# A change to a kernel

A Trainium2 kernel in Tile. Each change is traced through the code before it is run; then its result is given, and at the end why.

## The inputs

From the reference program:

~~~python
D_MODEL = 2048
BATCH = 1
SEQ = 256
DEPTH = 2
N_META = 16
GRID_W = 64
GLA_HEADS = 4
GLA_DK = 128
GLA_DV = 256
GLA_RANK = 16
GLA_TAU = 16.0
GLA_CHUNK = 64
NA_HEADS = 16
NA_DH = 64
NA_WIN_H = 8
NA_WIN_W = 16
NA_QB = 16
NA_KB = 32
D_FF = 4 * D_MODEL
DEEPNORM_ALPHA = (2 * DEPTH) ** 0.25
DEEPNORM_BETA = (8 * DEPTH) ** -0.25
LN_EPS = 1e-5
MIX_WIDTH = GLA_HEADS * GLA_DV + NA_HEADS * NA_DH
PROJ_SIZES = (GLA_HEADS * GLA_DK, GLA_HEADS * GLA_DK, GLA_HEADS * GLA_DV, GLA_HEADS * GLA_DV,
              2 * GLA_RANK, NA_HEADS * NA_DH, NA_HEADS * NA_DH, NA_HEADS * NA_DH)
kernel_name = "hybrid_gla_natten_deepnorm_encoder"
_drawn_inputs = setup_inputs
def setup_inputs(seed: int = 0) -> dict:
    key = jax.random.key(seed)
    ks = jax.random.split(key, 14)
    nrm = jax.random.normal
    f32 = jnp.float32
    p_total = sum(PROJ_SIZES)
    return {
        "x": nrm(ks[0], (BATCH, SEQ, D_MODEL), f32),
        "meta": nrm(ks[1], (N_META, D_MODEL), f32),
        "w_in": nrm(ks[2], (DEPTH, D_MODEL, p_total), f32) * D_MODEL ** -0.5,
        "gla_w_up": nrm(ks[3], (DEPTH, 2, GLA_RANK, GLA_HEADS * GLA_DK), f32) * GLA_RANK ** -0.5,
        "gla_b_up": 0.1 * nrm(ks[4], (DEPTH, 2, GLA_HEADS * GLA_DK), f32),
        "gla_norm_w": 1.0 + 0.02 * nrm(ks[5], (DEPTH, GLA_DV), f32),
        "na_rel_bias": 0.1 * nrm(ks[6], (DEPTH, NA_HEADS, 2 * NA_WIN_H - 1, 2 * NA_WIN_W - 1), f32),
        "w_out": nrm(ks[7], (DEPTH, MIX_WIDTH, D_MODEL), f32) * (MIX_WIDTH ** -0.5 * DEEPNORM_BETA),
        "ln1_w": 1.0 + 0.02 * nrm(ks[8], (DEPTH, D_MODEL), f32),
        "ln1_b": 0.02 * nrm(ks[9], (DEPTH, D_MODEL), f32),
        "w_ff1": nrm(ks[10], (DEPTH, D_MODEL, D_FF), f32) * D_MODEL ** -0.5,
        "w_ff2": nrm(ks[11], (DEPTH, D_FF, D_MODEL), f32) * (D_FF ** -0.5 * DEEPNORM_BETA),
        "ln2_w": 1.0 + 0.02 * nrm(ks[12], (DEPTH, D_MODEL), f32),
        "ln2_b": 0.02 * nrm(ks[13], (DEPTH, D_MODEL), f32),
    }
def setup_inputs(seed=0):
    import zlib
    import numpy as np
    out = dict(_drawn_inputs(seed))
    spreads = {}
    factors = {'gla_b_up': 6.293, 'gla_norm_w': 8.0, 'na_rel_bias': 8.0}
    for name, (base, spread) in spreads.items():
        noise = np.random.default_rng([zlib.crc32(name.encode()), seed]).standard_normal(out[name].shape)
        drawn = base * np.exp(spread * noise) if base else spread * noise
        out[name] = __import__('jax').numpy.asarray(drawn.astype(out[name].dtype))
    for name, factor in factors.items():
        out[name] = (out[name] * factor).astype(out[name].dtype)
    return out
~~~

## The kernel

This version passes the check below.

~~~python
from collections import deque
from contextlib import ExitStack
import concourse.bass as bass
import concourse.tile as tile
from concourse import mybir
F32 = mybir.dt.float32
F32R = mybir.dt.float32r
U8 = mybir.dt.uint8
AF = mybir.ActivationFunctionType
ALU = mybir.AluOpType
PSUM = bass.MemoryType.PSUM
P = 128
D = 2048
DC = D // P
T = 256
NM = 16
L = T + NM
DEPTH = 2
ROWS, GW = 4, 64
GH, GDK, GDV = 4, 128, 256
NAH, NAD = 16, 64
WIN_H, WIN_W = 8, 16
FFC = 64
WB = 1024
LRK = 98
KORDER = list(range(8, 16)) + list(range(8))
NK2 = 48
NKEY = P + NK2
ALPHA = (2 * DEPTH) ** 0.25
EPS = 1e-5
TAU = 16.0
NEG = -1e30
class Trunk:
    def __init__(self, ctx, tc, ins, out):
        self.ctx, self.tc, self.nc = ctx, tc, tc.nc
        self.i, self.out = ins, out
        self.bg, self.fg, self.credit = deque(), deque(), 0
        self.x = [None] * DC
        pool = lambda name, **k: ctx.enter_context(tc.tile_pool(name=name, **k))
        self.cp = pool("const", bufs=1)
        self.xp = pool("xhl", bufs=1)
        self.yp = pool("yhl", bufs=1)
        self.wp = pool("wst", bufs=3)
        self.pm = pool("pm", bufs=4, space=PSUM)
        self.pb = pool("pb", bufs=4, space=PSUM)
    def bank(self):
        return self.pb.tile([P, 512], F32, name="bg", tag="bg")
    def consts(self):
        nc, c = self.nc, self.cp
        t = lambda n, s, d=F32: c.tile(s, d, name=n, tag=n)
        self.vec = t("vec", [P, DEPTH, 66])
        nc.sync.dma_start(self.vec, self.i["vec"].rearrange("l p v -> p l v"))
        self.ident = t("ident", [P, P])
        nc.sync.dma_start(self.ident, self.i["ident"])
        self.sel = t("sel", [LRK, 2])
        nc.sync.dma_start(self.sel, self.i["sel"])
        self.qmask = t("qmask", [NM, NK2])
        nc.sync.dma_start(self.qmask, self.i["qmask"])
        self.mask = t("mask", [P, 7, P], U8)
        raw = self.wp.tile([P, WB], F32, name="raw", tag="raw")[:, :7 * P].rearrange("p (l c) -> p l c", l=7)
        nc.sync.dma_start(raw, self.i["mask"])
        nc.gpsimd.tensor_copy(self.mask, raw)
        self.ones = {}
        for n in (GDV, 4 * P, D):
            self.ones[n] = t(f"ones{n}", [P, P])
            nc.gpsimd.memset(self.ones[n], 1.0 / n)
        self.eps = t("eps", [P, 1])
        nc.gpsimd.memset(self.eps, EPS)
        self.one = t("one", [P, 1])
        nc.gpsimd.memset(self.one, 1.0)
    @staticmethod
    def step(q, n):
        while n > 0 and q:
            try:
                next(q[0])
                n -= 1
            except StopIteration:
                q.popleft()
    def pump(self, fg, bg):
        self.step(self.fg, fg)
        self.credit += bg
        while self.credit >= 1:
            self.step(self.bg, 1)
            self.credit -= 1
    def drain(self):
        while self.bg or self.fg:
            self.step(self.bg, 1)
            self.step(self.fg, 1)
    def weights(self, ap, parts=1):
        nc = self.nc
        size = ap.shape[-1]
        raw, wh, wl = (self.wp.tile([P, WB], d, name=nm, tag=nm)[:, :size]
                       for nm, d in (("raw", F32), ("wh", F32R), ("wl", F32R)))
        for p in range(parts):
            c = slice(p * size // parts, (p + 1) * size // parts)
            nc.sync.dma_start(raw[:, c], ap[:, c])
            nc.scalar.copy(wh[:, c], raw[:, c])
            nc.vector.tensor_tensor(wl[:, c], raw[:, c], wh[:, c].bitcast(F32), ALU.subtract)
        return wh, wl
    def three(self, o, wh, wl, c, xh, xl, n, first, last):
        mm = self.nc.tensor.matmul
        mm(o, lhsT=wh[:, c:c + P], rhs=xh[:, :n], start=first, stop=False)
        mm(o, lhsT=wh[:, c:c + P], rhs=xl[:, :n], start=False, stop=False)
        mm(o, lhsT=wl[:, c:c + P], rhs=xh[:, :n], start=False, stop=last)
    def by_k(self, w, acts, n, evict, before=None):
        ps = [self.pm.tile([P, 512], F32, name="mm", tag="mm") for _ in range(4)]
        nk = len(acts)
        for k in range(nk):
            if k % 2 == 0:
                if before:
                    before(k)
                with self.behind(before == self.apply and k == 0):
                    wh, wl = self.weights(w[k // 2], 2 if before == self.load_x and k < 4 else 1)
            for p, (a, b) in enumerate(((wh, 0), (wl, 0), (wh, 1))):
                for m in range(4):
                    c = (k % 2) * 512 + m * P
                    self.nc.tensor.matmul(ps[m][:, :n], lhsT=a[:, c:c + P], rhs=acts[k][b][:, :n],
                                          start=k + p == 0, stop=k == nk - 1 and p == 2)
        for m in range(4):
            evict(m, ps[m][:, :n])
    def behind(self, on):
        s = ExitStack()
        if on:
            for ins in self.norm["steps"]:
                s.enter_context(self.tc.issue_after(ins))
        return s
    def by_m(self, w, acts, ns, evict, pump=(0, 0)):
        nk = len(acts)
        per = nk // 8
        for m, n in enumerate(ns):
            ps = self.pm.tile([P, 512], F32, name="mm", tag="mm")
            for k in range(nk):
                if k % 8 == 0:
                    wh, wl = self.weights(w[m * per + k // 8])
                self.three(ps[:, :n], wh, wl, (k % 8) * P, *acts[k], n, k == 0, k == nk - 1)
                if k % 8 == 7 and k < nk - 1:
                    self.pump(*pump)
            evict(m, ps[:, :n])
            self.pump(*pump)
    def split(self, src, hi, lo):
        self.nc.scalar.copy(hi, src)
        self.nc.vector.tensor_tensor(lo, src, hi.bitcast(F32), ALU.subtract)
    def pair(self, pool, name, c):
        return tuple(pool.tile([P, L], F32R, name=f"{name}{s}{c}", tag=f"{name}{s}{c}") for s in "hl")
    def layer(self, l):
        nc, tc = self.nc, self.tc
        self.l = l
        self.full = l + 1 < DEPTH
        self.n = n = L if self.full else T
        win = self.i["win"][l]
        with ExitStack() as actx:
            pool = lambda name, **k: actx.enter_context(tc.tile_pool(name=name, **k))
            a = pool("att", bufs=1)
            t = lambda nm, s: a.tile(s, F32, name=nm, tag=nm)
            self.qk = [t(f"qk{h}", [P, 2, L]) for h in range(GH)]
            self.be = [t(f"be{h}", [P, 2, L]) for h in range(GH)]
            self.on = [t(f"on{c}", [P, L]) for c in range(8)]
            self.vt = a
            self.V = [t(f"V{i}", [P if i < 2 else NM, GH * GDV]) for i in range(3)]
            self.y = [None] * DC
            with tc.tile_pool(name="early", bufs=1) as self.ep:
                before = self.load_x if l == 0 else self.apply
                self.by_k(win[0], self.x, n, self.ev_q, before=before)
                self.gate_weights()
                if l == 0:
                    self.consts()
                self.fg.append(self.gates())
                self.by_m(win[1], self.x, [L] * 4, self.ev_k, pump=(1, 0))
                self.by_m(win[2], self.x, [L] * 4, lambda m, ps: self.ev_v(m, ps), pump=(1, 0))
                self.drain()
            self.a2 = pool("att2", bufs=2)
            for h in range(GH):
                self.bg.append(self.gla_head(h))
            self.by_m(win[3], self.x, [L] * 4, lambda m, ps: self.ev_v(4 + m, ps), pump=(1, 0.9))
            for g in range(6):
                ns = [n if (4 * g + m) % 3 == 0 else L for m in range(4)]
                self.by_m(win[4 + g], self.x, ns, lambda m, ps: self.ev_na(4 * g + m, ps), pump=(1, 0.9))
            for g in range(2):
                self.by_m(win[10 + g], self.x, [n] * 4, lambda m, ps: self.ev_r(4 * g + m, ps), pump=(2, 2))
            self.drain()
        self.tail([self.y[c] for c in KORDER])
    def load_x(self, k):
        nc = self.nc
        raw = self.ep.tile([P, 2, L], F32, name="xraw", tag="xraw", bufs=3)
        nc.sync.dma_start(raw, self.i["xT"][:, k:k + 2, :])
        for c in range(2):
            self.x[k + c] = h, lo = self.pair(self.xp, "x", k + c)
            self.split(raw[:, c, :], h, lo)
    def gate_weights(self):
        nc, l, e = self.nc, self.l, self.ep
        self.wraw = e.tile([LRK, 2, GH * GDK], F32, name="wraw", tag="wraw")
        self.traw = e.tile([P, 2, 3, L], F32, name="traw", tag="traw")
        nc.sync.dma_start(self.wraw, self.i["wup"][l])
        nc.sync.dma_start(self.traw, self.i["tri"])
    def gates(self):
        nc, e = self.nc, self.ep
        wh, wl = self.weights(self.i["wlr"][self.l])
        tri = e.tile([P, 2, 3, L], F32R, name="tri", tag="tri")
        nc.scalar.copy(tri, self.traw)
        yield
        uh = e.tile([LRK, 2, GH * GDK], F32R, name="uph", tag="uph")
        up = e.tile([LRK, 2, GH * GDK], F32R, name="up", tag="up")
        nc.scalar.copy(uh, self.wraw)
        nc.vector.tensor_scalar(self.wraw, self.wraw, self.sel[:, 0:1], None, ALU.mult)
        nc.vector.scalar_tensor_tensor(up, uh.bitcast(F32), self.sel[:, 1:2], self.wraw, ALU.mult, ALU.add)
        ps = self.bank()
        o = ps[:32, :L]
        for k in range(DC):
            xh, xl = self.x[k]
            nc.tensor.matmul(o, lhsT=wh[:, k * 32:k * 32 + 32], rhs=xh, start=k == 0, stop=False)
            nc.tensor.matmul(o, lhsT=wh[:, k * 32:k * 32 + 32], rhs=xl, start=False, stop=False)
            nc.tensor.matmul(o, lhsT=wl[:, k * 32:k * 32 + 32], rhs=xh, start=False, stop=k == DC - 1)
        lr = e.tile([LRK, L], F32R, name="lr", tag="lr")
        nc.gpsimd.memset(lr[96:LRK, :].bitcast(F32), 1.0)
        nc.scalar.copy(lr[0:32, :], o)
        nc.scalar.copy(lr[64:96, :], o)
        nc.vector.tensor_tensor(lr[32:64, :], o, lr[0:32, :].bitcast(F32), ALU.subtract)
        yield
        g = {}
        for d in range(2):
            for i in range(3):
                n = P if i < 2 else NM
                z = self.bank()[:n, :]
                nc.tensor.matmul(z, lhsT=lr[:, i * P:i * P + n], rhs=up[:, d, :], start=True, stop=True)
                t = e.tile([P, 512], F32, name="gt", tag="gt", bufs=2)[:n]
                g[d, i] = tuple(e.tile([P, 512], F32R, name=f"g{s}{d}{i}", tag=f"g{s}{d}{i}")[:n] for s in "hl")
                nc.scalar.activation(t, z, AF.Abs)
                nc.scalar.activation(t, t, AF.Exp, scale=-1.0)
                nc.scalar.activation(t, t, AF.Ln, bias=self.one[:n, :])
                nc.vector.scalar_tensor_tensor(t, z, 0.0, t, ALU.min, ALU.subtract)
                self.split(t, *g[d, i])
                yield
        for h in range(GH):
            c = slice(h * GDK, h * GDK + GDK)
            for d in range(2):
                ps = self.bank()[:, :L]
                for i in range(3):
                    n = P if i < 2 else NM
                    for s in range(2):
                        nc.tensor.matmul(ps, lhsT=g[d, i][s][:, c], rhs=tri[:n, d, i, :],
                                         start=i + s == 0, stop=i + s == 3)
                (nc.scalar.copy if d else nc.vector.tensor_copy)(self.be[h][:, d, :], ps)
            yield
    def ev_q(self, m, ps):
        self.nc.scalar.mul(self.qk[m][:, 0, :self.n], ps, GDK ** -0.5)
    def ev_k(self, m, ps):
        self.nc.scalar.copy(self.qk[m][:, 1, :], ps)
    def ev_v(self, c, ps):
        vt = self.vt.tile([P, L], F32, name="gvt", tag="gvt", bufs=2)
        self.nc.scalar.copy(vt, ps)
        self.fg.append(self.v_rows(c, vt))
    def v_rows(self, c, vt):
        nc, pt = self.nc, self.bank()
        for i in range(3):
            n = P if i < 2 else NM
            nc.tensor.transpose(pt[:n, i * P:i * P + P], vt[:, i * P:i * P + n], self.ident)
        for i in range(3):
            n = P if i < 2 else NM
            nc.vector.tensor_copy(self.V[i][:, c * P:c * P + P], pt[:n, i * P:i * P + P])
        yield
    def ev_na(self, j, ps):
        nc, m = self.nc, j % 3
        src = ps[:, :T].rearrange("p (r t w) -> p t r w", t=2, r=ROWS)
        if m == 0:
            t = self.a2.tile([P, L], F32, name="nq", tag="nq")
            nc.scalar.mul(t[:, :T].rearrange("p (t r w) -> p t r w", t=2, r=ROWS), src, NAD ** -0.5)
            if self.full:
                nc.vector.tensor_scalar(t[:, T:], ps[:, T:], NAD ** -0.5, None, ALU.mult)
            self.nqkv = [t]
            return
        t = self.a2.tile([P, 2, NKEY], F32, name=f"n{m}", tag=f"n{m}")
        nc.scalar.copy(t[:, :, :P].rearrange("p t (r w) -> p t r w", r=ROWS), src)
        nc.vector.tensor_copy(t[:, :, P + 32:], ps[:, None, T:L].to_broadcast([P, 2, NM]))
        grid = lambda a: a.rearrange("p (r w) -> p r w", r=ROWS)
        for h, lo in ((0, 0), (1, 24)):
            nc.gpsimd.tensor_copy(grid(t[:, h, P:P + 32]), grid(t[:, 1 - h, :P])[:, :, lo:lo + 8])
        self.nqkv.append(t)
        if m == 2:
            self.fg.append(self.na_pair(j // 3, *self.nqkv))
    def ev_r(self, c, ps):
        nc, n, pool = self.nc, self.n, self.nc.gpsimd
        e, s, p = (self.a2.tile([P, L], F32, name=x, tag=x)[:, :n] for x in ("re", "rs", "rp"))
        nc.scalar.activation(s, ps, AF.Abs)
        nc.scalar.activation(e, s, AF.Exp, scale=-1.0)
        nc.scalar.activation(s, e, AF.Ln, bias=self.one)
        nc.scalar.activation(s, s, AF.Exp, scale=-1.0)
        nc.vector.scalar_tensor_tensor(p, ps, 0.0, e, ALU.min, ALU.mult)
        nc.vector.scalar_tensor_tensor(p, ps, 0.0, p, ALU.max, ALU.add)
        pool.tensor_scalar(e, e, self.one, None, ALU.add)
        pool.tensor_tensor(e, e, s, ALU.mult)
        pool.tensor_scalar(e, e, -1.0, 2.0, ALU.mult, ALU.add)
        pool.tensor_tensor(s, e, s, ALU.mult)
        pool.tensor_tensor(p, p, s, ALU.mult)
        self.ready(c)
        pool.tensor_tensor(p, p, self.on[c][:, :n], ALU.mult)
        self.y[c] = h, lo = self.pair(self.yp, "y", c)
        self.split(p, h[:, :n], lo[:, :n])
    def ready(self, c):
        while self.heads <= c // 2:
            self.step(self.bg, 1)
    def newton(self, y, v, eps, t):
        nc = self.nc
        nc.scalar.activation(y, v, AF.Ln, bias=eps)
        a = nc.scalar.activation(y, y, AF.Exp, scale=-0.5)
        nc.vector.scalar_tensor_tensor(t, v, eps, y, ALU.add, ALU.mult)
        nc.vector.scalar_tensor_tensor(t, t, -0.5, y, ALU.mult, ALU.mult)
        b = nc.vector.scalar_tensor_tensor(y, t, 1.5, y, ALU.add, ALU.mult)
        return a, b
    def gla_head(self, h):
        nc, n, full, a2 = self.nc, self.n, self.full, self.a2
        if h == 0:
            self.heads = 0
        be, qk = self.be[h], self.qk[h]
        bf, eb = be[:, 0, :], be[:, 1, :]
        A = a2.tile([P, 6, P], F32, name="A", tag="A")
        Am = a2.tile([NM, L], F32, name="Am", tag="Am")
        level = lambda: a2.tile([P, 2, L], F32, name="lev", tag="lev", bufs=3)
        q2 = level()[:, 0, :]
        nc.gpsimd.tensor_scalar(q2[:, :n], qk[:, 0, :n], 2.0, None, ALU.mult)
        for lv in (7, 0, 1, 2, 3, 4, 5, 6, 8):
            w = L if full and lv <= 4 else T
            if lv:
                B, hb = 1 << lv, 1 << (lv - 1)
                nb = w // B
                t = level()
                v = lambda a: a[:, :w].rearrange("p (b h) -> p b h", h=B)
                f, e, tq, tk = v(bf), v(eb), v(t[:, 0, :]), v(t[:, 1, :])
                mf = f[:, :, hb - 1:hb].to_broadcast([P, nb, hb])
                me = e[:, :, hb:hb + 1].to_broadcast([P, nb, hb])
                tt = lambda o, x, y: nc.gpsimd.tensor_tensor(o, x, y, ALU.subtract)
                tt(tq[:, :, hb:], f[:, :, hb:], mf)
                tt(tq[:, :, :hb], me, e[:, :, :hb])
                tt(tk[:, :, :hb], mf, f[:, :, :hb])
                tt(tk[:, :, hb:], e[:, :, hb:], me)
                nc.scalar.activation(t[:, :, :w], t[:, :, :w], AF.Exp)
                nc.vector.tensor_tensor(t[:, :, :w], t[:, :, :w], qk[:, :, :w], ALU.mult)
                q, k = t[:, 0, :], t[:, 1, :]
            else:
                q, k = q2, qk[:, 1, :]
            ps = self.bank()
            for s in range(2):
                c, r = (s, s) if lv < 8 else (s, 1 - s)
                nc.tensor.matmul(ps[:, s * P:s * P + P], lhsT=k[:, c * P:c * P + P], rhs=q[:, r * P:r * P + P],
                                 start=True, stop=True)
            if full and lv <= 4:
                nc.tensor.matmul(ps[:NM, T:L], lhsT=k[:, T:L], rhs=q[:, T:L], start=True, stop=True)
            p2 = ps[:, :T].rearrange("p (s c) -> p s c", s=2)
            if lv >= 7:
                nc.scalar.copy(A[:, 1:4:2, :] if lv == 8 else A[:, 0:5:4, :], p2)
            else:
                mk = self.mask[:, lv:lv + 1, :].to_broadcast([P, 2, P])
                nc.vector.copy_predicated(A[:, 0:5:4, :], mk, p2)
            if full and lv == 0:
                nc.vector.tensor_copy(Am[:, T:L], ps[:NM, T:L])
            elif full and lv <= 4:
                nc.vector.copy_predicated(Am[:, T:L], self.mask[:NM, lv, :NM], ps[:NM, T:L])
            yield
        t = level()
        bm, e0 = bf[:, L - 1:L], eb[:, 0:1]
        ts = nc.gpsimd.tensor_scalar
        ts(t[:, 0, :T], bf[:, :T], bm, None, ALU.subtract)
        ts(t[:, 1, T:L], bf[:, T:L], bm, -1.0, ALU.subtract, ALU.mult)
        ts(t[:, 0, T:L], eb[:, T:L], e0, -1.0, ALU.subtract, ALU.mult)
        ts(t[:, 1, :T], eb[:, :T], e0, None, ALU.subtract)
        nc.scalar.activation(t, t, AF.Exp)
        nc.vector.tensor_tensor(t[:, 0, :n], t[:, 0, :n], qk[:, 0, :n], ALU.mult)
        nc.vector.tensor_tensor(t[:, 1, :], t[:, 1, :], qk[:, 1, :], ALU.mult)
        ps = self.bank()
        nc.tensor.matmul(ps[:NM, :T], lhsT=t[:, 1, T:L], rhs=t[:, 0, :T], start=True, stop=True)
        if full:
            for s in range(2):
                nc.tensor.matmul(ps[:, T + s * NM:T + s * NM + NM], lhsT=t[:, 1, s * P:s * P + P],
                                 rhs=t[:, 0, T:L], start=True, stop=True)
            nc.vector.tensor_copy(A[:, 2:6:3, :NM], ps[:, T:T + 2 * NM].rearrange("p (s c) -> p s c", s=2))
        nc.scalar.copy(Am[:, :T], ps[:NM, :T])
        yield
        af = A.rearrange("p s c -> p (s c)")
        os_ = []
        sq = a2.tile([P, 2, L], F32, name="sq", tag="sq", bufs=1)
        for e in range(2):
            o = self.bank()[:, :n]
            c = slice(h * GDV + e * P, h * GDV + e * P + P)
            nc.tensor.matmul(o, lhsT=self.V[0][:, c], rhs=af[:, :n], start=True, stop=False)
            nc.tensor.matmul(o, lhsT=self.V[1][:, c], rhs=af[:, 384:384 + n], start=False, stop=False)
            nc.tensor.matmul(o, lhsT=self.V[2][:, c], rhs=Am[:, :n], start=False, stop=True)
            nc.scalar.activation(sq[:, e, :n], o, AF.Square)
            os_.append(o)
            yield
        nc.gpsimd.tensor_tensor(sq[:, 0, :n], sq[:, 0, :n], sq[:, 1, :n], ALU.add)
        ms = self.bank()[:, :n]
        nc.tensor.matmul(ms, lhsT=self.ones[GDV], rhs=sq[:, 0, :n], start=True, stop=True)
        rs = a2.tile([P, L], F32, name="grs", tag="grs", bufs=1)[:, :n]
        tn = a2.tile([P, L], F32, name="gtn", tag="gtn", bufs=1)[:, :n]
        self.newton(rs, ms, self.eps, tn)
        yield
        for e in range(2):
            nc.vector.scalar_tensor_tensor(self.on[2 * h + e][:, :n], os_[e], self.vec[:, self.l, 64 + e:65 + e], rs,
                                           ALU.mult, ALU.mult)
        self.heads = h + 1
        yield
    def softmax(self, s, st, u):
        nc = self.nc
        nc.vector.tensor_reduce(st[:, 0:u], s, mybir.AxisListType.X, ALU.max, negate=True)
        for t in range(u):
            nc.scalar.activation(s[:, t, :], s[:, t, :], AF.Exp, bias=st[:, t:t + 1], accum_out=st[:, u + t:u + t + 1])
        nc.vector.reciprocal(st[:, 2 * u:3 * u], st[:, u:2 * u])
        r = st[:, 2 * u:3 * u, None].to_broadcast([s.shape[0], u, s.shape[2]])
        nc.gpsimd.tensor_tensor(s, s, r, ALU.mult)
    def na_pair(self, c, q, k, v):
        nc, b = self.nc, self.a2
        heads = [slice(hh * NAD, hh * NAD + NAD) for hh in range(2)]
        two = lambda a: a.rearrange("p (t c) -> p t c", t=2)
        bias = b.tile([P, 4, NKEY], F32, name="nb", tag="nb")
        nc.sync.dma_start(bias, self.i["nab"][self.l, c])
        s = b.tile([P, 4, NKEY], F32, name="ns", tag="ns")
        st = b.tile([P, 12], F32, name="nst", tag="nst")
        ps = [self.bank() for _ in range(2)]
        for t in range(2):
            for hh, hs in enumerate(heads):
                nc.tensor.matmul(ps[hh][:, t * NKEY:t * NKEY + NKEY], lhsT=q[hs, t * P:t * P + P], rhs=k[hs, t, :],
                                 start=True, stop=True)
        for hh in range(2):
            nc.vector.tensor_tensor(s[:, hh:4:2, :], two(ps[hh][:, :2 * NKEY]), bias[:, 2 * hh:2 * hh + 2, :], ALU.add)
        self.softmax(s, st, 4)
        yield
        if self.full:
            sm = b.tile([NM, 2, NK2], F32, name="ms", tag="ms")
            mt = b.tile([NM, 6], F32, name="mst", tag="mst")
            for hh, hs in enumerate(heads):
                ps = self.bank()
                nc.tensor.matmul(ps[:NM, :NK2], lhsT=q[hs, T:L], rhs=k[hs, 0, P:], start=True, stop=True)
                nc.vector.tensor_tensor(sm[:, hh, :], ps[:NM, :NK2], self.qmask, ALU.add)
            self.softmax(sm, mt, 2)
            yield
        pv = self.bank()
        for t in range(2):
            nc.tensor.transpose(pv[:, t * P:t * P + P], v[:, t, :P], self.ident)
            nc.tensor.transpose(pv[:NK2, T + t * P:T + t * P + P], v[:, t, P:], self.ident)
        v1 = b.tile([P, 2, P], F32, name="v1", tag="v1")
        v2 = b.tile([NK2, 2, P], F32, name="v2", tag="v2")
        nc.scalar.copy(v1, two(pv[:, :T]))
        nc.vector.tensor_copy(v2, two(pv[:NK2, T:]))
        yield
        p1 = b.tile([P, 4, P], F32, name="p1", tag="p1", bufs=1)
        p2 = b.tile([NK2, 4, P], F32, name="p2", tag="p2", bufs=1)
        for t in range(2):
            pt = self.bank()
            for hh in range(2):
                u = 2 * t + hh
                nc.tensor.transpose(pt[:, hh * P:hh * P + P], s[:, u, :P], self.ident)
                nc.tensor.transpose(pt[:NK2, T + hh * P:T + hh * P + P], s[:, u, P:], self.ident)
            nc.scalar.copy(p1[:, 2 * t:2 * t + 2, :], two(pt[:, :T]))
            nc.vector.tensor_copy(p2[:, 2 * t:2 * t + 2, :], two(pt[:NK2, T:]))
        yield
        if self.full:
            pt = self.bank()
            for t in range(2):
                nc.tensor.transpose(pt[:NK2, t * NM:t * NM + NM], sm[:, t, :], self.ident[:NM, :NM])
            pm = b.tile([NK2, 2, NM], F32, name="pm", tag="pm")
            nc.vector.tensor_copy(pm, two(pt[:NK2, :2 * NM]))
        po = self.bank()
        for u in range(4):
            t, hs = u // 2, heads[u % 2]
            r = po[hs, t * P:t * P + P]
            nc.tensor.matmul(r, lhsT=v1[:, t, hs], rhs=p1[:, u, :], start=True, stop=False)
            nc.tensor.matmul(r, lhsT=v2[:, t, hs], rhs=p2[:, u, :], start=False, stop=True)
        if self.full:
            for t, hs in enumerate(heads):
                nc.tensor.matmul(po[hs, T:L], lhsT=v2[:, 0, hs], rhs=pm[:, t, :], start=True, stop=True)
        self.y[8 + c] = h, lo = self.pair(self.yp, "y", 8 + c)
        src = po[:, :T].rearrange("p (t r w) -> p t r w", t=2, r=ROWS)
        perm = lambda a: a[:, :T].rearrange("p (r t w) -> p t r w", t=2, r=ROWS)
        self.split(src, perm(h), perm(lo))
        if self.full:
            self.split(po[:, T:L], h[:, T:L], lo[:, T:L])
        yield
    def tail(self, y):
        nc, tc, l, n = self.nc, self.tc, self.l, self.n
        last = l == DEPTH - 1
        with ExitStack() as c:
            pool = lambda name, **k: c.enter_context(tc.tile_pool(name=name, **k))
            self.lp = pool("ln", bufs=1)
            self.l3 = pool("ln3", bufs=3)
            acc = self.acc = self.lp.tile([P, DC, L], F32, name="acc", tag="acc")
            up = pool("u", bufs=1)
            for k in range(DC):
                h, lo = self.x[k]
                nc.gpsimd.tensor_tensor(acc[:, k, :n], h[:, :n].bitcast(F32), lo[:, :n].bitcast(F32), ALU.add)
            for g in range(4):
                f = lambda m, ps: self.ln_part(4 * g + m, 0, ps)
                if g:
                    self.by_m(self.i["wout"][l, g], y, [n] * 4, f, pump=(1, 0))
                else:
                    self.by_k(self.i["wout"][l, 0], y, n, f)
            self.ln_stats(0)
            for half in range(2):
                u = []
                def ev_f(m, ps, g):
                    k = 4 * g + m
                    h, lo = self.pair(self.yp, "y", k) if k < DC else self.pair(up, "u", k)
                    t = self.l3.tile([P, L], F32, name="ft", tag="ft")[:, :n]
                    nc.scalar.activation(t, ps, AF.Relu)
                    nc.vector.tensor_tensor(t, t, t, ALU.mult)
                    self.split(t, h[:, :n], lo[:, :n])
                    u.append((h, lo))
                for g in range(8):
                    f = lambda m, ps: ev_f(m, ps, g)
                    w = self.i["wff1"][l, 8 * half + g]
                    if half or g:
                        self.by_m(w, self.x, [n] * 4, f)
                    else:
                        self.by_k(w, self.x, n, f, before=self.apply)
                def ev_2(m, ps, g):
                    k = 4 * g + m
                    a = acc[:, k, :n]
                    if half == 0:
                        nc.vector.scalar_tensor_tensor(a, a, ALPHA, ps, ALU.mult, ALU.add)
                    else:
                        self.ln_part(k, 1, ps)
                for g in range(4):
                    self.by_m(self.i["wff2"][l, half, g], u, [n] * 4, lambda m, ps: ev_2(m, ps, g),
                              pump=(1, 0))
            self.ln_stats(1)
            if last:
                self.ln_out()
    def ln_part(self, k, which, ps):
        nc, n, acc, tt = self.nc, self.n, self.acc, self.nc.vector.tensor_tensor
        a = acc[:, k, :n]
        if k > 3:
            tt(a, a, ps, ALU.add)
        else:
            nc.vector.scalar_tensor_tensor(a, a, 1.0 if which else ALPHA, ps, ALU.mult, ALU.add)
        if k == 0:
            t = lambda nm: self.lp.tile([P, L], F32, name=nm, tag=nm)[:, :n]
            self.s1, self.s2, self.cs = t("s1"), t("s2"), t("cs")
        if k < 3:
            return
        wide = lambda v, m: v[:, None, :].to_broadcast([P, m, n])
        if k == 3:
            p = self.bank()[:, :n]
            tt(self.s2, acc[:, 0, :n], acc[:, 1, :n], ALU.add)
            nc.gpsimd.tensor_tensor(self.s1, acc[:, 2, :n], a, ALU.add)
            tt(self.s2, self.s2, self.s1, ALU.add)
            nc.tensor.matmul(p, lhsT=self.ones[4 * P], rhs=self.s2, start=True, stop=True)
            nc.scalar.copy(self.cs, p)
            tt(acc[:, :4, :n], acc[:, :4, :n], wide(self.cs, 4), ALU.subtract)
        for j in range(4) if k == 3 else [k]:
            d = acc[:, j, :n]
            sq = self.s2 if j == 0 else self.l3.tile([P, L], F32, name="sqv", tag="sqv")[:, :n]
            nc.scalar.activation(sq, d, AF.Square)
            if j == DC - 1:
                self.last = d, sq
            elif j == 1:
                nc.gpsimd.tensor_tensor(self.s1, acc[:, 0, :n], d, ALU.add)
            elif j > 1:
                nc.gpsimd.tensor_tensor(self.s1, self.s1, d, ALU.add)
            if 0 < j < DC - 1:
                tt(self.s2, self.s2, sq, ALU.add)
        if k == DC - 2:
            self.fg.append(self.ln_sums())
        if k < DC - 1:
            b = acc[:, k + 1, :n]
            if which:
                nc.gpsimd.tensor_tensor(b, b, self.cs, ALU.subtract)
            else:
                nc.vector.scalar_tensor_tensor(b, b, ALPHA, self.cs, ALU.mult, ALU.subtract)
    def ln_sums(self):
        n, one = self.n, self.ones[D]
        self.p12 = [self.bank()[:, :n] for _ in range(2)]
        for p, s in zip(self.p12, (self.s1, self.s2)):
            self.nc.tensor.matmul(p, lhsT=one, rhs=s, start=True, stop=False)
        yield
    def ln_stats(self, which):
        nc, n, lp = self.nc, self.n, self.lp
        t = lambda nm: lp.tile([P, L], F32, name=nm, tag=nm)[:, :n]
        p1, p2 = self.p12
        for p, s in zip(self.p12, self.last):
            nc.tensor.matmul(p, lhsT=self.ones[D], rhs=s, start=False, stop=True)
        var, rs, tn, mu = t("var"), t("rs"), t("tn"), t("mu")
        nc.scalar.activation(tn, p1, AF.Square)
        nc.scalar.copy(mu, p1)
        v = nc.vector.tensor_tensor(var, p2, tn, ALU.subtract)
        self.norm = dict(mu=mu, rs=rs, base=32 * which, layer=self.l, n=n, acc=self.acc, centred=0, scaled=0)
        self.ln_wide(2, 0, nc.vector)
        a, b = self.newton(rs, var, self.eps, tn)
        self.norm["steps"] = [x.ins for x in (a, v)]
    def ln_wide(self, upto, op, eng):
        f = self.norm
        key, by, alu = ("centred", f["mu"], ALU.subtract) if op == 0 else ("scaled", f["rs"], ALU.mult)
        a, m = f[key], upto - f[key]
        if m > 0:
            v = f["acc"][:, a:upto, :f["n"]]
            eng.tensor_tensor(v, v, by[:, None, :].to_broadcast([P, m, f["n"]]), alu)
            f[key] = upto
    def ln_chunk(self, k):
        f = self.norm
        v = lambda o: self.vec[:, f["layer"], f["base"] + o + k:f["base"] + o + k + 1]
        return f["acc"][:, k, :f["n"]], (v(0), v(DC))
    def apply(self, k):
        nc, n = self.nc, self.norm["n"]
        if k == 0:
            self.ln_wide(1, 1, nc.vector)
            self.ln_wide(2, 1, nc.vector)
        for c in (k, k + 1):
            a, how = self.ln_chunk(c)
            self.x[c] = h, lo = self.pair(self.xp, "x", c)
            nc.scalar.activation(h[:, :n], a, AF.Identity, bias=how[1], scale=how[0])
            nc.gpsimd.tensor_scalar(a, a, how[0], how[1], ALU.mult, ALU.add)
            nc.vector.tensor_tensor(lo[:, :n], a, h[:, :n].bitcast(F32), ALU.subtract)
        if k < DC - 2:
            self.ln_wide(k + 4, 0, nc.vector)
            self.ln_wide(k + 4, 1, nc.vector)
    def ln_out(self):
        nc = self.nc
        for k in range(0, DC, 2):
            self.ln_wide(k + 2, 0, nc.vector)
        for k in range(0, DC, 2):
            self.ln_wide(k + 2, 1, nc.gpsimd if k % 8 == 6 else nc.vector)
            for c in (k, k + 1):
                a, (w, b) = self.ln_chunk(c)
                if c % 4 == 1:
                    (nc.gpsimd if c % 8 == 1 else nc.vector).tensor_scalar(a, a, w, b, ALU.mult, ALU.add)
                else:
                    nc.scalar.activation(a, a, AF.Identity, bias=b, scale=w)
            nc.sync.dma_start(self.out[:, k:k + 2, :], self.norm["acc"][:, k:k + 2, :self.n])
def layout(inputs):
    import numpy as np
    a = {k: np.asarray(v) for k, v in inputs.items()}
    f = np.float32
    x = np.concatenate([a["x"][0], a["meta"]], axis=0)
    o = {"xT": x.reshape(L, DC, P).transpose(2, 1, 0)}
    w = a["w_in"]
    q, k, v, r = w[:, :, 0:512], w[:, :, 512:1024], w[:, :, 1024:2048], w[:, :, 2048:3072]
    lr, nq, nk, nv = w[:, :, 3072:3104], w[:, :, 3104:4128], w[:, :, 4128:5152], w[:, :, 5152:6176]
    c = lambda m, j: m[:, :, j * P:j * P + P]
    cols = [q, k, v] + [c(m, j) for j in range(8) for m in (nq, nk, nv)] + [r]
    def tiles(m, kinds, halves=1):
        d, kk, n = m.shape
        nk = kk // P // halves
        m = m.reshape(d, halves, nk, P, n // 512, 512).transpose(0, 1, 4, 2, 3, 5)
        out = np.empty((d, halves, n // 512, nk // 2, P, WB), f)
        for g in range(n // 512):
            s = m[:, :, g]
            if g in kinds:
                s = s.reshape(d, halves, nk // 2, 2, P, 512).transpose(0, 1, 2, 4, 3, 5)
            else:
                s = s.reshape(d, halves, nk // 8, 8, P, 4, P).transpose(0, 1, 5, 2, 4, 3, 6)
            out[:, :, g] = s.reshape(d, halves, nk // 2, P, WB)
        return out if halves > 1 else out[:, 0]
    o["win"] = tiles(np.concatenate(cols, axis=2), (0,))
    o["wlr"] = lr.reshape(DEPTH, DC, P, 32).transpose(0, 2, 1, 3).reshape(DEPTH, P, 512)
    o["wout"] = tiles(a["w_out"].reshape(DEPTH, DC, P, D)[:, KORDER].reshape(DEPTH, D, D), (0,))
    o["wff1"] = tiles(a["w_ff1"], (0,))
    o["wff2"] = tiles(a["w_ff2"], (), 2)
    wup = np.zeros((DEPTH, LRK, 2, GH * GDK), f)
    for s in range(0, 96, 32):
        wup[:, s:s + 16, 0], wup[:, s + 16:s + 32, 1] = a["gla_w_up"][:, 0], a["gla_w_up"][:, 1]
    wup[:, 96] = wup[:, 97] = a["gla_b_up"]
    o["wup"] = wup
    low = np.zeros(LRK, bool)
    low[64:96] = low[97] = True
    o["sel"] = np.stack([low, 1 - 2 * low], axis=1).astype(f)
    per = lambda m: m.reshape(DEPTH, DC, P).transpose(0, 2, 1)
    o["vec"] = np.concatenate([per(a["ln1_w"]), per(a["ln1_b"]), per(a["ln2_w"]), per(a["ln2_b"]),
                               a["gla_norm_w"].reshape(DEPTH, 2, P).transpose(0, 2, 1)], axis=2)
    p = np.arange(P)
    rb = a["na_rel_bias"]
    nab = np.zeros((DEPTH, NAH, 2, P, NKEY), f)
    qr, qc = p // 32, p % 32
    for t in range(2):
        kr = np.concatenate([p // 32, np.arange(32) // 8])
        kc = np.concatenate([t * 32 + p % 32, (32, 24)[t] + np.arange(32) % 8])
        cc = t * 32 + qc
        cs = np.clip(cc - WIN_W // 2, 0, GW - WIN_W)
        inside = (kc[None] >= cs[:, None]) & (kc[None] < cs[:, None] + WIN_W)
        dr = kr[None] - qr[:, None] + WIN_H - 1
        dc = np.clip(kc[None] - cc[:, None], -(WIN_W - 1), WIN_W - 1) + WIN_W - 1
        nab[:, :, t, :, :160] = np.where(inside, rb[:, :, dr, dc], f(NEG))
    o["nab"] = nab.reshape(DEPTH, 8, 4, P, NKEY).transpose(0, 1, 3, 2, 4)
    seq = np.concatenate([NM + np.arange(T), np.arange(NM)])
    tri = np.zeros((2, 3 * P, L), f)
    tri[0, :L] = (seq[:, None] <= seq[None]) / TAU
    tri[1, :L] = (seq[:, None] < seq[None]) / TAU
    o["tri"] = tri.reshape(2, 3, P, L).transpose(2, 0, 1, 3)
    xor = p[:, None] ^ p[None]
    lev = np.where(xor == 0, 0, np.floor(np.log2(np.maximum(xor, 1))) + 1)
    o["mask"] = np.stack([lev == i for i in range(7)], axis=1).astype(f)
    o["ident"] = np.eye(P, dtype=f)
    qm = np.zeros((NM, NK2), f)
    qm[:, :32] = NEG
    o["qmask"] = qm
    return {k: np.ascontiguousarray(v) for k, v in o.items()}
def program(nc, arrays):
    ins = {n: nc.dram_tensor(f"in_{n}", a.shape, mybir.dt.from_np(a.dtype), kind="ExternalInput").ap()
           for n, a in arrays.items()}
    out = nc.dram_tensor("out_0", (P, DC, T), F32, kind="ExternalOutput").ap()
    with tile.TileContext(nc) as tc, ExitStack() as ctx:
        nc.scalar.preload_act_table_set("natural_log_exp_and_others")
        k = Trunk(ctx, tc, ins, out)
        for l in range(DEPTH):
            k.layer(l)
def kernel(**inputs):
    import numpy as np
    import concourse.bacc as bacc
    from concourse.bass_utils import run_bass_kernel_spmd as run
    arrays = layout(inputs)
    nc = bacc.Bacc("TRN2", target_bir_lowering=False, num_devices=1)
    program(nc, arrays)
    r = run(nc, [{f"in_{n}": a for n, a in arrays.items()}], core_ids=[0])
    got = r.results[0]["out_0"]
    return np.ascontiguousarray(got.transpose(2, 1, 0).reshape(1, T, D))
~~~

## The check

Each version is built for the chip and then run in the instruction-level simulator with its race detector on. The run must end, and the outputs must be finite and agree with the reference within bounds. A version can fail by a data race, a semaphore race, a deadlock, NaN or inf, wrong values, a read of memory that it has not written, or a refusal by the build. The simulator fills memory that was never written with NaN and refuses most reads of bytes that still belong to an earlier tile. Tile gives a tile its slot at its first write; tiles of one tag take their slots in the order in which the code first writes them, while other ready work may be reordered; a deadlock over slots is found when the kernel is built.

## Change 1, to the kernel above

~~~diff
--- before.py
+++ after.py
@@ -102,28 +102,20 @@
         mm(o, lhsT=wh[:, c:c + P], rhs=xh[:, :n], start=first, stop=False)
         mm(o, lhsT=wh[:, c:c + P], rhs=xl[:, :n], start=False, stop=False)
         mm(o, lhsT=wl[:, c:c + P], rhs=xh[:, :n], start=False, stop=last)
-    def by_k(self, w, acts, n, evict, before=None):
+    def by_k(self, w, acts, n, before=lambda k: None, fine=0, late=0):
         ps = [self.pm.tile([P, 512], F32, name="mm", tag="mm") for _ in range(4)]
         nk = len(acts)
         for k in range(nk):
             if k % 2 == 0:
-                if before:
-                    before(k)
-                with self.behind(before == self.apply and k == 0):
-                    wh, wl = self.weights(w[k // 2], 2 if before == self.load_x and k < 4 else 1)
+                before(k)
+                with self.tc.issue_after(self.norm["start"]) if k < late else ExitStack():
+                    wh, wl = self.weights(w[k // 2], 2 if k < fine else 1)
             for p, (a, b) in enumerate(((wh, 0), (wl, 0), (wh, 1))):
                 for m in range(4):
                     c = (k % 2) * 512 + m * P
                     self.nc.tensor.matmul(ps[m][:, :n], lhsT=a[:, c:c + P], rhs=acts[k][b][:, :n],
                                           start=k + p == 0, stop=k == nk - 1 and p == 2)
-        for m in range(4):
-            evict(m, ps[m][:, :n])
-    def behind(self, on):
-        s = ExitStack()
-        if on:
-            for ins in self.norm["steps"]:
-                s.enter_context(self.tc.issue_after(ins))
-        return s
+        return [p[:, :n] for p in ps]
     def by_m(self, w, acts, ns, evict, pump=(0, 0)):
         nk = len(acts)
         per = nk // 8
@@ -157,10 +149,14 @@
             self.on = [t(f"on{c}", [P, L]) for c in range(8)]
             self.vt = a
             self.V = [t(f"V{i}", [P if i < 2 else NM, GH * GDV]) for i in range(3)]
-            self.y = [None] * DC
+            self.y, self.done = [None] * DC, set()
             with tc.tile_pool(name="early", bufs=1) as self.ep:
-                before = self.load_x if l == 0 else self.apply
-                self.by_k(win[0], self.x, n, self.ev_q, before=before)
+                if l:
+                    ps = self.by_k(win[0], self.x, n, self.apply, late=6)
+                else:
+                    ps = self.by_k(win[0], self.x, n, self.load_x, fine=4)
+                for m in range(4):
+                    self.ev_q(m, ps[m])
                 self.gate_weights()
                 if l == 0:
                     self.consts()
@@ -176,9 +172,15 @@
                 ns = [n if (4 * g + m) % 3 == 0 else L for m in range(4)]
                 self.by_m(win[4 + g], self.x, ns, lambda m, ps: self.ev_na(4 * g + m, ps), pump=(1, 0.9))
             for g in range(2):
-                self.by_m(win[10 + g], self.x, [n] * 4, lambda m, ps: self.ev_r(4 * g + m, ps), pump=(2, 2))
+                self.by_m(win[10 + g], self.x, [n] * 4, lambda m, ps: self.ev_r(4 * g + m, ps), pump=(1, 2))
+            y = [self.y[c] for c in KORDER]
+            ps = self.by_k(self.i["wout"][l, 0], y, n, self.mixed)
             self.drain()
-        self.tail([self.y[c] for c in KORDER])
+        self.tail(y, ps)
+    def mixed(self, k):
+        self.pump(2, 2)
+        while not self.done.issuperset(KORDER[k:k + 2]):
+            self.step(self.fg, 1)
     def load_x(self, k):
         nc = self.nc
         raw = self.ep.tile([P, 2, L], F32, name="xraw", tag="xraw", bufs=3)
@@ -276,6 +278,7 @@
             nc.gpsimd.tensor_copy(grid(t[:, h, P:P + 32]), grid(t[:, 1 - h, :P])[:, :, lo:lo + 8])
         self.nqkv.append(t)
         if m == 2:
+            self.y[8 + j // 3] = self.pair(self.yp, "y", 8 + j // 3)
             self.fg.append(self.na_pair(j // 3, *self.nqkv))
     def ev_r(self, c, ps):
         nc, n, pool = self.nc, self.n, self.nc.gpsimd
@@ -291,21 +294,27 @@
         pool.tensor_scalar(e, e, -1.0, 2.0, ALU.mult, ALU.add)
         pool.tensor_tensor(s, e, s, ALU.mult)
         pool.tensor_tensor(p, p, s, ALU.mult)
+        self.y[c] = self.pair(self.yp, "y", c)
+        self.fg.append(self.gated(c, p))
+    def gated(self, c, p):
+        n, (h, lo) = self.n, self.y[c]
+        yield
         self.ready(c)
-        pool.tensor_tensor(p, p, self.on[c][:, :n], ALU.mult)
-        self.y[c] = h, lo = self.pair(self.yp, "y", c)
+        self.nc.gpsimd.tensor_tensor(p, p, self.on[c][:, :n], ALU.mult)
+        yield
         self.split(p, h[:, :n], lo[:, :n])
+        self.done.add(c)
+        yield
     def ready(self, c):
         while self.heads <= c // 2:
             self.step(self.bg, 1)
     def newton(self, y, v, eps, t):
         nc = self.nc
         nc.scalar.activation(y, v, AF.Ln, bias=eps)
-        a = nc.scalar.activation(y, y, AF.Exp, scale=-0.5)
+        nc.scalar.activation(y, y, AF.Exp, scale=-0.5)
         nc.vector.scalar_tensor_tensor(t, v, eps, y, ALU.add, ALU.mult)
         nc.vector.scalar_tensor_tensor(t, t, -0.5, y, ALU.mult, ALU.mult)
-        b = nc.vector.scalar_tensor_tensor(y, t, 1.5, y, ALU.add, ALU.mult)
-        return a, b
+        nc.vector.scalar_tensor_tensor(y, t, 1.5, y, ALU.add, ALU.mult)
     def gla_head(self, h):
         nc, n, full, a2 = self.nc, self.n, self.full, self.a2
         if h == 0:
@@ -467,14 +476,15 @@
         if self.full:
             for t, hs in enumerate(heads):
                 nc.tensor.matmul(po[hs, T:L], lhsT=v2[:, 0, hs], rhs=pm[:, t, :], start=True, stop=True)
-        self.y[8 + c] = h, lo = self.pair(self.yp, "y", 8 + c)
+        h, lo = self.y[8 + c]
         src = po[:, :T].rearrange("p (t r w) -> p t r w", t=2, r=ROWS)
         perm = lambda a: a[:, :T].rearrange("p (r t w) -> p t r w", t=2, r=ROWS)
         self.split(src, perm(h), perm(lo))
         if self.full:
             self.split(po[:, T:L], h[:, T:L], lo[:, T:L])
-        yield
-    def tail(self, y):
+        self.done.add(8 + c)
+        yield
+    def tail(self, y, ps):
         nc, tc, l, n = self.nc, self.tc, self.l, self.n
         last = l == DEPTH - 1
         with ExitStack() as c:
@@ -484,14 +494,15 @@
             acc = self.acc = self.lp.tile([P, DC, L], F32, name="acc", tag="acc")
             up = pool("u", bufs=1)
             for k in range(DC):
-                h, lo = self.x[k]
-                nc.gpsimd.tensor_tensor(acc[:, k, :n], h[:, :n].bitcast(F32), lo[:, :n].bitcast(F32), ALU.add)
-            for g in range(4):
-                f = lambda m, ps: self.ln_part(4 * g + m, 0, ps)
-                if g:
-                    self.by_m(self.i["wout"][l, g], y, [n] * 4, f, pump=(1, 0))
+                h, lo = (t[:, :n].bitcast(F32) for t in self.x[k])
+                if k < 4:
+                    nc.vector.tensor_tensor(acc[:, k, :n], h, lo, ALU.add)
+                    self.ln_part(k, 0, ps[k])
                 else:
-                    self.by_k(self.i["wout"][l, 0], y, n, f)
+                    nc.gpsimd.tensor_tensor(acc[:, k, :n], h, lo, ALU.add)
+            self.shift(4, 0)
+            for g in range(1, 4):
+                self.by_m(self.i["wout"][l, g], y, [n] * 4, lambda m, ps: self.ln_part(4 * g + m, 0, ps), pump=(1, 0))
             self.ln_stats(0)
             for half in range(2):
                 u = []
@@ -509,7 +520,8 @@
                     if half or g:
                         self.by_m(w, self.x, [n] * 4, f)
                     else:
-                        self.by_k(w, self.x, n, f, before=self.apply)
+                        for m, ps in enumerate(self.by_k(w, self.x, n, self.apply, late=6)):
+                            f(m, ps)
                 def ev_2(m, ps, g):
                     k = 4 * g + m
                     a = acc[:, k, :n]
@@ -558,12 +570,14 @@
                 tt(self.s2, self.s2, sq, ALU.add)
         if k == DC - 2:
             self.fg.append(self.ln_sums())
-        if k < DC - 1:
-            b = acc[:, k + 1, :n]
-            if which:
-                nc.gpsimd.tensor_tensor(b, b, self.cs, ALU.subtract)
-            else:
-                nc.vector.scalar_tensor_tensor(b, b, ALPHA, self.cs, ALU.mult, ALU.subtract)
+        if k < DC - 1 and (which or k > 3):
+            self.shift(k + 1, which)
+    def shift(self, k, which):
+        b = self.acc[:, k, :self.n]
+        if which:
+            self.nc.gpsimd.tensor_tensor(b, b, self.cs, ALU.subtract)
+        else:
+            self.nc.vector.scalar_tensor_tensor(b, b, ALPHA, self.cs, ALU.mult, ALU.subtract)
     def ln_sums(self):
         n, one = self.n, self.ones[D]
         self.p12 = [self.bank()[:, :n] for _ in range(2)]
@@ -579,19 +593,18 @@
         var, rs, tn, mu = t("var"), t("rs"), t("tn"), t("mu")
         nc.scalar.activation(tn, p1, AF.Square)
         nc.scalar.copy(mu, p1)
-        v = nc.vector.tensor_tensor(var, p2, tn, ALU.subtract)
+        nc.vector.tensor_tensor(var, p2, tn, ALU.subtract)
         self.norm = dict(mu=mu, rs=rs, base=32 * which, layer=self.l, n=n, acc=self.acc, centred=0, scaled=0)
         self.ln_wide(2, 0, nc.vector)
-        a, b = self.newton(rs, var, self.eps, tn)
-        self.norm["steps"] = [x.ins for x in (a, v)]
+        self.newton(rs, var, self.eps, tn)
     def ln_wide(self, upto, op, eng):
         f = self.norm
         key, by, alu = ("centred", f["mu"], ALU.subtract) if op == 0 else ("scaled", f["rs"], ALU.mult)
         a, m = f[key], upto - f[key]
         if m > 0:
             v = f["acc"][:, a:upto, :f["n"]]
-            eng.tensor_tensor(v, v, by[:, None, :].to_broadcast([P, m, f["n"]]), alu)
             f[key] = upto
+            return eng.tensor_tensor(v, v, by[:, None, :].to_broadcast([P, m, f["n"]]), alu)
     def ln_chunk(self, k):
         f = self.norm
         v = lambda o: self.vec[:, f["layer"], f["base"] + o + k:f["base"] + o + k + 1]
@@ -600,7 +613,7 @@
         nc, n = self.nc, self.norm["n"]
         if k == 0:
             self.ln_wide(1, 1, nc.vector)
-            self.ln_wide(2, 1, nc.vector)
+            self.norm["start"] = self.ln_wide(2, 1, nc.vector).ins
         for c in (k, k + 1):
             a, how = self.ln_chunk(c)
             self.x[c] = h, lo = self.pair(self.xp, "x", c)
@@ -608,7 +621,8 @@
             nc.gpsimd.tensor_scalar(a, a, how[0], how[1], ALU.mult, ALU.add)
             nc.vector.tensor_tensor(lo[:, :n], a, h[:, :n].bitcast(F32), ALU.subtract)
         if k < DC - 2:
-            self.ln_wide(k + 4, 0, nc.vector)
+            with self.tc.issue_after(self.norm["start"]):
+                self.ln_wide(k + 4, 0, nc.vector)
             self.ln_wide(k + 4, 1, nc.vector)
     def ln_out(self):
         nc = self.nc
~~~

### Trace

1. Hunks in order.
- `by_k`: no `evict`; returns four `ps` views (pool `pm`, tag `mm`); `fine`/`late` replace the comparisons with `before`; `behind` goes.
- `layer`: `self.done` added; `ev_q` is called on the returned views; r pump becomes (1, 2); `wout[l, 0]` runs before `drain`, inside the attention pools; `mixed` added.
- `ev_na`/`ev_r`: the `y` pair is created early; `gated` carries the multiply and split, holding `rp` (att2, 2 slots) for longer.
- `newton`: returns nothing.
- `na_pair`: writes the existing pair, then `done.add`.
- `tail`: takes `ps`; `acc` chunks 0..3 are added on the vector engine; `ln_part` is called inline; `shift(4, 0)` follows the loop.
- `ln_part`: `shift` is factored out with a new condition.
- `ln_stats`, `ln_wide`, `apply`: `norm["start"]` replaces `steps`; one `issue_after` added.

2. Names. In layer 0, `self.norm` does not exist during the first `by_k`. There `late` is 0, so `k < late` is false and the conditional picks `ExitStack()` without evaluating `self.norm["start"]`. With `late=6`, `before(k)` runs first, and `apply(0)` sets `start`. `ln_wide(1, 1)` leaves `scaled`=1, then `ln_wide(2, 1)` has a=1, m=1 and returns the instruction; `.ins` exists on it. `newton`'s old return value was used only by the removed `steps`. Closed.

3. Can the ordering edges form a cycle? `start` is a vector op that needs `rs` and `acc`. The block at k=0,2,4 traces the vector subtract of `weights`, which must follow `start`. Does `start` need those weights? Its chain is `ln_stats`, whose matmuls use `s1`, `s2` and the earlier weight tiles, all traced before. `wl` for k=0 takes a slot from earlier `by_m` tiles, freed by their matmuls and not by `start`. The edge on `ln_wide(k + 4, 0)` also goes from later to earlier: at k=0 it covers chunks 2..3, at k=12 chunks 14..15. No edge points backwards.

4. Are all `y` entries real when `y = [self.y[c] for c in KORDER]` is built? `ev_na` with m == 2 sets 8..15 over j=2,5,..,23; `ev_r` sets 0..7. No `None` remains. The bytes are written later, by `na_pair` and `gated`. At k=0 `mixed` requires {8, 9}, at k=8 {0, 1}, at k=14 {6, 7}; `done.add` comes after the `split` calls in both generators, so each matmul is traced after its writers and gets a RAW dependency. Columns: n is L in layer 0, where `if self.full` writes T:L; n is T in layer 1, where `perm` covers all of :T. No NaN columns are read.

5. Can `mixed` spin for ever at trace time? `step` on an empty queue returns, so a missing `done` entry would loop. Every pair has exactly one queued generator, and each adds its index when stepped. `gated` calls `ready`, which steps `bg`; `heads` was reset to 0 when head 0 started during `win[3]`, so layer 0's value 4 does not linger. `gla_head` never steps `fg`, so no generator re-enters itself. The loop ends.

6. The `rp` slots. In layer 0 the last `na_pair` has five steps; one is taken after `ev_na`. m=0 takes two and m=1 takes two, finishing it. At m=2, the pump before `ev_r(2)` takes `gated(0)` only to its first bare `yield`. So `ev_r(2)` writes p(2) with two slots while the reads of p(0) are not yet traced. Does p(2) wait on something that waits on p(2)? p(2) needs the release of p(0), hence the multiply and split of `gated(0)`. Those need p(0), `on[0]` and the `yh0`/`yl0` slots. `on[0]` comes from `gla_head(0)`, using `bg` banks, V, A and `be`. None reads p(2) or any `mm` bank, so p(2) is delayed but other ready work can be placed first.

7. The same question at its worst point. Steps continue: `gated(0)` ends before `ev_r(3)`, `gated(1)` after `ev_r(4)`, `gated(2)` before `ev_r(6)`, `gated(3)` after `ev_r(7)`. p(6) and p(7) await `gated(4)` and `gated(5)`, traced inside `by_k`: `mixed(0)` takes two steps of `gated(4)`, and its split comes in `mixed(2)`, after the k=0,1 matmuls. Those matmuls write four new `mm` tiles, the third needing the bank of c=6, which p(6)'s read of `ps` holds. Chain: wout bank 2 → p(6) → split of `gated(4)` → `on[4]` → head 2. Does that split or head 2 need a wout matmul? Head 2 uses `pb`, not `pm`; the split writes `yh4`/`yl4`, whose former readers lie in the previous tail. No return path exists, so the graph is acyclic. First writes of `rp` and of `mm` keep their own tag orders, and neither tag's order opposes the other's.

8. `bg` banks. A head holds two `os_` banks, then `ms`: three of four. By `fg` order every `na_pair` is traced before the first `gated`; a `na_pair` step takes two banks at once and releases them from its own reads, so four suffice. The wout accumulators are in `pm`, separate banks.

9. `ps` after the attention pools close. `drain` uses only `bg` banks, so it asks for no `mm` slot while the four `mm` tiles, in `pm`, which stays open, are held. `by_m` for g=1 allocates `mm` after `ln_part(0..3)` has been traced reading all four. All reads of `rp` and `on` are traced before the pools end.

10. Tail arithmetic. For k<4 the vector engine adds two SBUF F32 views starting at partition 0, then `ln_part` scales by ALPHA and adds `ps[k]`. At k=3 only `acc[:, :4]` is used, already written. `shift(4, 0)` follows the loop, so chunk 4 exists; it is `acc*ALPHA - cs` before `ln_part(4)` adds its product. The guard `which or k > 3` skips only the k=3, which=0 shift, so chunk 4 is shifted once; for which=1, k=3 still shifts. `ln_sums` is queued at k=14 and run by the pump after that eviction, before `ln_stats`. Values are unchanged.

11. Engines of moved work: the multiply in `gated` is on SBUF for gpsimd, and `split` from SBUF runs on scalar and vector. No gpsimd PSUM operand appears. `rp` written in place is tracked as one tile, with semaphores by Tile.

12. Weighing: the riskiest new access is the write of `rp` ahead of the traced reads of the tile two back, combined with the wout banks; it is closed by `self.nc.gpsimd.tensor_tensor(p, p, self.on[c][:, :n], ALU.mult)` depending on no wout bank in `pm`. A slot deadlock is the remaining small risk. The forecast is that the version passes.

Verdict before the run: it passes the check (chance of passing: 86 in 100).

### Result

The version passed the check.

## Why change 1 passed

A near version read memory that it had not written, or went out of bounds:

~~~text
RuntimeError: Attempt to read data for sbuf tensor yh6_4786 (id: 606) accessed memory that's uninitialized
~~~

From that version to this one:

~~~diff
--- before.py
+++ after.py
@@ -150,5 +150,5 @@
             self.vt = a
             self.V = [t(f"V{i}", [P if i < 2 else NM, GH * GDV]) for i in range(3)]
-            self.y = [None] * DC
+            self.y, self.done = [None] * DC, set()
             with tc.tile_pool(name="early", bufs=1) as self.ep:
                 if l:
@@ -175,7 +175,11 @@
                 self.by_m(win[10 + g], self.x, [n] * 4, lambda m, ps: self.ev_r(4 * g + m, ps), pump=(1, 2))
             y = [self.y[c] for c in KORDER]
-            ps = self.by_k(self.i["wout"][l, 0], y, n, lambda k: self.pump(1, 2))
+            ps = self.by_k(self.i["wout"][l, 0], y, n, self.mixed)
             self.drain()
         self.tail(y, ps)
+    def mixed(self, k):
+        self.pump(2, 2)
+        while not self.done.issuperset(KORDER[k:k + 2]):
+            self.step(self.fg, 1)
     def load_x(self, k):
         nc = self.nc
@@ -275,4 +279,5 @@
         self.nqkv.append(t)
         if m == 2:
+            self.y[8 + j // 3] = self.pair(self.yp, "y", 8 + j // 3)
             self.fg.append(self.na_pair(j // 3, *self.nqkv))
     def ev_r(self, c, ps):
@@ -299,4 +304,5 @@
         yield
         self.split(p, h[:, :n], lo[:, :n])
+        self.done.add(c)
         yield
     def ready(self, c):
@@ -471,5 +477,5 @@
             for t, hs in enumerate(heads):
                 nc.tensor.matmul(po[hs, T:L], lhsT=v2[:, 0, hs], rhs=pm[:, t, :], start=True, stop=True)
-        self.y[8 + c] = h, lo = self.pair(self.yp, "y", 8 + c)
+        h, lo = self.y[8 + c]
         src = po[:, :T].rearrange("p (t r w) -> p t r w", t=2, r=ROWS)
         perm = lambda a: a[:, :T].rearrange("p (r t w) -> p t r w", t=2, r=ROWS)
@@ -477,4 +483,5 @@
         if self.full:
             self.split(po[:, T:L], h[:, T:L], lo[:, T:L])
+        self.done.add(8 + c)
         yield
     def tail(self, y, ps):
~~~

The easiest place to break is trace order. `by_k` reads `acts[k]` while the splits that write chunks 4 to 7 are still queued in `fg`, and a matmul traced before its writer gets no dependency on it.

Recounted for layer 0: after the last r pump, `gated(0)` to `gated(3)` are finished. `gated(4)` to `gated(7)` remain, three counted steps each, twelve in all.

The near version took one step per pair, `self.pump(1, 2)`. By k=14 that makes eight steps: three for chunk 4, three for chunk 5, and two for chunk 6, which stop after the multiply and before the split. The k=14 matmuls read chunk 6 (those of k=15 read chunk 7), so `yh6` is read unwritten, which is the name in the message.

Here `mixed` takes two steps per call, so all twelve are done by k=10. `while not self.done.issuperset(KORDER[k:k + 2])` makes the rule explicit, because `self.done.add(c)` follows the split. By this count the loop body does not fire in layer 0; the doubled pump already suffices.

The deciding rule is that a read must be traced after its writer; that the near version breaks it follows from the code's queues and is confirmed by the message. The layer is likely 0; the message does not name it.

On a chip. No chip run of this version is shown, and a pass in the simulator leaves that open.

The trace in hindsight. No step's conclusion is false here. Step 3 misnames one input: the matmuls of `ln_stats` read `self.last` with `self.ones[D]`, while `s1` and `s2` are read by `ln_sums` and no weight tile is read by either; all of these are still traced before `start`, so no cycle follows. Step 4 decided it: `done.add` follows `split`, and `mixed` requires {6, 7} at k=14. The recount agrees with steps 6 and 7, including the split of `gated(4)` in `mixed(2)` and wout bank 2 being that of c=6. Step 12 ranked the `rp` slots as riskiest, while the near run failed on the y writes that step 4 had closed. The pass settles the doubts about a slot deadlock and about the `issue_after` edges. No step rests on left-out lines. The trace did not count the steps left at each k, so it did not show that `pump(2, 2)` alone suffices.

To carry over. When a producer moves into a queue of generators stepped between matmuls, count the steps left at each reading trip and check that the write itself, not an earlier yield, is traced before the read.
